# Retiming of the expert-query matmuls on TensorE and their ScalarE evacuations inside the PEER row loop

A Trainium2 kernel in raw Bass, reviewed for correctness before it was run.

## The reference

~~~python
import math
import jax, jax.numpy as jnp
from jax import lax
import numpy as np
D_MODEL = 1024
BATCH = 1
SEQ = 256
DEPTH = 1
HEAD_DIM = 64
D_MIX = D_MODEL
MOBA_HEADS = 8
MOBA_BLOCK = 256
MOBA_TOPK = 3
DIFF_HEADS = 4
DIFF_V_DIM = 2 * HEAD_DIM
Q_BLOCK = 128
MOBA_W = MOBA_HEADS * HEAD_DIM
DIFF_QK_W = DIFF_HEADS * 2 * HEAD_DIM
DIFF_V_W = DIFF_HEADS * DIFF_V_DIM
PROJ_COLS = 3 * MOBA_W + 2 * DIFF_QK_W + DIFF_V_W
SPLITS = (MOBA_W, 2 * MOBA_W, 3 * MOBA_W, 3 * MOBA_W + DIFF_QK_W, 3 * MOBA_W + 2 * DIFF_QK_W)
PEER_HEADS = 8
PEER_N_KEYS = 128
PEER_N_EXPERTS = PEER_N_KEYS * PEER_N_KEYS
PEER_D_QUERY = 256
PEER_D_HALF = PEER_D_QUERY // 2
PEER_TOPK = 16
PEER_CHUNK = 128
RMS_EPS = 1e-6
kernel_name = 'hybrid_moba_diffattn_peer_layer'
def rms_norm(x, g):
    xf = x.astype(jnp.float32)
    y = xf * lax.rsqrt(jnp.mean(xf * xf, axis=-1, keepdims=True) + RMS_EPS)
    return (y * g.astype(jnp.float32)).astype(x.dtype)
def alibi_slopes(n):
    return jnp.asarray(2.0 ** (-8.0 * np.arange(1, n + 1) / n), dtype=jnp.float32)
def lambda_init_fn(layer):
    return 0.8 - 0.6 * math.exp(-0.3 * layer)
def split_heads(t, n, dh):
    b, s, _ = t.shape
    return t.reshape(b, s, n, dh).transpose(0, 2, 1, 3)
def moba_query_block(q_blk, idx, k_blocks, v_blocks, q_start, slopes):
    n_h, n_q, d = q_blk.shape
    kk = idx.shape[-1]
    scale = d ** -0.5
    pos_q = q_start + jnp.arange(n_q, dtype=jnp.int32)
    own = q_start // MOBA_BLOCK
    blk_off = jnp.arange(MOBA_BLOCK, dtype=jnp.int32)
    h_ix = jnp.arange(n_h)[:, None, None]
    k_sel = k_blocks[h_ix, idx]
    v_sel = v_blocks[h_ix, idx]
    pos_sel = idx[..., None] * MOBA_BLOCK + blk_off
    s_sel = jnp.einsum('hqd,hqkjd->hqkj', q_blk, k_sel).astype(jnp.float32) * scale
    s_sel = s_sel - slopes[:, None, None, None] * (pos_q[None, :, None, None] - pos_sel).astype(jnp.float32)
    s_sel = jnp.where((idx < own)[..., None], s_sel, -jnp.inf)
    k_own = lax.dynamic_index_in_dim(k_blocks, own, axis=1, keepdims=False)
    v_own = lax.dynamic_index_in_dim(v_blocks, own, axis=1, keepdims=False)
    dist_own = pos_q[:, None] - (own * MOBA_BLOCK + blk_off)[None, :]
    s_own = jnp.einsum('hqd,hjd->hqj', q_blk, k_own).astype(jnp.float32) * scale
    s_own = s_own - slopes[:, None, None] * dist_own.astype(jnp.float32)
    s_own = jnp.where(dist_own >= 0, s_own, -jnp.inf)
    s = jnp.concatenate([s_sel.reshape(n_h, n_q, kk * MOBA_BLOCK), s_own], axis=-1)
    p = jax.nn.softmax(s, axis=-1).astype(v_own.dtype)
    p_sel = p[..., :kk * MOBA_BLOCK].reshape(n_h, n_q, kk, MOBA_BLOCK)
    p_own = p[..., kk * MOBA_BLOCK:]
    return jnp.einsum('hqkj,hqkjd->hqd', p_sel, v_sel) + jnp.einsum('hqj,hjd->hqd', p_own, v_own)
def moba_attention(q, k, v):
    b, n_h, s, d = q.shape
    nb = -(-s // MOBA_BLOCK)
    kk = min(MOBA_TOPK, nb)
    pad = nb * MOBA_BLOCK - s
    k_blocks = jnp.pad(k, ((0, 0), (0, 0), (0, pad), (0, 0))).reshape(b, n_h, nb, MOBA_BLOCK, d)
    v_blocks = jnp.pad(v, ((0, 0), (0, 0), (0, pad), (0, 0))).reshape(b, n_h, nb, MOBA_BLOCK, d)
    k_mean = jnp.mean(k_blocks.astype(jnp.float32), axis=3)
    gate = jnp.einsum('bhsd,bhnd->bhsn', q.astype(jnp.float32), k_mean)
    pos = jnp.arange(s, dtype=jnp.int32)
    past = jnp.arange(nb, dtype=jnp.int32)[None, :] < (pos // MOBA_BLOCK)[:, None]
    gate = jnp.where(past, gate, -jnp.inf)
    _, sel = lax.top_k(gate, kk)
    nqb = s // Q_BLOCK
    q_r = q.reshape(b, n_h, nqb, Q_BLOCK, d).transpose(0, 2, 1, 3, 4)
    sel_r = sel.reshape(b, n_h, nqb, Q_BLOCK, kk).transpose(0, 2, 1, 3, 4)
    starts = jnp.arange(nqb, dtype=jnp.int32) * Q_BLOCK
    slopes = alibi_slopes(n_h)
    def per_batch(args):
        q_b, sel_b, kb, vb = args
        return lax.map(lambda a: moba_query_block(a[0], a[1], kb, vb, a[2], slopes), (q_b, sel_b, starts))
    out = lax.map(per_batch, (q_r, sel_r, k_blocks, v_blocks))
    return out.transpose(0, 1, 3, 2, 4).reshape(b, s, n_h * d)
def diff_attention(q1, q2, k1, k2, v, lam):
    b, n_h, s, d = q1.shape
    scale = d ** -0.5
    slopes = alibi_slopes(n_h)[:, None, None]
    outs = []
    for i in range(s // Q_BLOCK):
        s0, e = i * Q_BLOCK, (i + 1) * Q_BLOCK
        dist = (jnp.arange(s0, e)[:, None] - jnp.arange(e)[None, :]).astype(jnp.float32)
        bias = jnp.where(dist >= 0, -slopes * dist, -jnp.inf)
        a1 = jax.nn.softmax(jnp.einsum('bhqd,bhkd->bhqk', q1[:, :, s0:e], k1[:, :, :e]).astype(jnp.float32) * scale + bias, axis=-1)
        a2 = jax.nn.softmax(jnp.einsum('bhqd,bhkd->bhqk', q2[:, :, s0:e], k2[:, :, :e]).astype(jnp.float32) * scale + bias, axis=-1)
        a = (a1 - lam * a2).astype(v.dtype)
        outs.append(jnp.einsum('bhqk,bhkd->bhqd', a, v[:, :, :e]))
    return jnp.concatenate(outs, axis=2)
def peer_ffn(x, w_query, sub_keys, u, v):
    b, s, dm = x.shape
    xt = x.reshape(b * s // PEER_CHUNK, PEER_CHUNK, dm)
    def chunk(xc):
        q = (xc @ w_query).reshape(PEER_CHUNK, PEER_HEADS, 2, PEER_D_HALF)
        sc = jnp.einsum('chpd,hpnd->chpn', q, sub_keys).astype(jnp.float32)
        s1, i1 = lax.top_k(sc[:, :, 0], PEER_TOPK)
        s2, i2 = lax.top_k(sc[:, :, 1], PEER_TOPK)
        cand = (s1[..., :, None] + s2[..., None, :]).reshape(PEER_CHUNK, PEER_HEADS, PEER_TOPK * PEER_TOPK)
        cand_idx = (i1[..., :, None] * PEER_N_KEYS + i2[..., None, :]).reshape(PEER_CHUNK, PEER_HEADS, PEER_TOPK * PEER_TOPK)
        best, pos = lax.top_k(cand, PEER_TOPK)
        experts = jnp.take_along_axis(cand_idx, pos, axis=-1)
        g = jax.nn.softmax(best, axis=-1)
        u_sel = u[experts]
        v_sel = v[experts]
        h = jax.nn.gelu(jnp.einsum('cd,chkd->chk', xc, u_sel), approximate=False)
        act = (h.astype(jnp.float32) * g).astype(v_sel.dtype)
        return jnp.einsum('chk,chkd->cd', act, v_sel)
    return lax.map(chunk, xt).reshape(b, s, dm)
def setup_inputs(seed: int = 0) -> dict:
    key = jax.random.key(seed)
    ks = jax.random.split(key, 13)
    f32 = jnp.float32
    def nrm(k, shape, scale):
        return jax.random.normal(k, shape, f32) * scale
    def gain(k, shape):
        return 1.0 + 0.02 * jax.random.normal(k, shape, f32)
    return {
        'x': nrm(ks[0], (BATCH, SEQ, D_MODEL), 1.0),
        'norm1_g': gain(ks[1], (DEPTH, D_MODEL)),
        'w_in': nrm(ks[2], (DEPTH, D_MODEL, PROJ_COLS), D_MODEL ** -0.5),
        'moba_qk_norm_g': gain(ks[3], (DEPTH, 2, HEAD_DIM)),
        'diff_qk_norm_g': gain(ks[4], (DEPTH, 2, HEAD_DIM)),
        'diff_lambda': nrm(ks[5], (DEPTH, 4, HEAD_DIM), 0.1),
        'diff_subln_g': gain(ks[6], (DEPTH, DIFF_V_DIM)),
        'w_out': nrm(ks[7], (DEPTH, D_MIX, D_MODEL), D_MIX ** -0.5),
        'norm2_g': gain(ks[8], (DEPTH, D_MODEL)),
        'peer_w_query': nrm(ks[9], (DEPTH, D_MODEL, PEER_HEADS * PEER_D_QUERY), D_MODEL ** -0.5),
        'peer_sub_keys': nrm(ks[10], (DEPTH, PEER_HEADS, 2, PEER_N_KEYS, PEER_D_HALF), PEER_D_HALF ** -0.5),
        'peer_u': nrm(ks[11], (DEPTH, PEER_N_EXPERTS, D_MODEL), D_MODEL ** -0.5),
        'peer_v': nrm(ks[12], (DEPTH, PEER_N_EXPERTS, D_MODEL), 0.3),
    }
def reference(x, norm1_g, w_in, moba_qk_norm_g, diff_qk_norm_g, diff_lambda, diff_subln_g, w_out, norm2_g, peer_w_query, peer_sub_keys, peer_u, peer_v):
    b, s, _ = x.shape
    for l in range(DEPTH):
        lam_init = lambda_init_fn(l)
        h = rms_norm(x, norm1_g[l])
        proj = h @ w_in[l]
        mq, mk, mv, dq, dk, dv = jnp.split(proj, SPLITS, axis=-1)
        mq = rms_norm(split_heads(mq, MOBA_HEADS, HEAD_DIM), moba_qk_norm_g[l, 0])
        mk = rms_norm(split_heads(mk, MOBA_HEADS, HEAD_DIM), moba_qk_norm_g[l, 1])
        moba_out = moba_attention(mq, mk, split_heads(mv, MOBA_HEADS, HEAD_DIM))
        dq = rms_norm(dq.reshape(b, s, DIFF_HEADS, 2, HEAD_DIM).transpose(0, 2, 3, 1, 4), diff_qk_norm_g[l, 0])
        dk = rms_norm(dk.reshape(b, s, DIFF_HEADS, 2, HEAD_DIM).transpose(0, 2, 3, 1, 4), diff_qk_norm_g[l, 1])
        lam_p = diff_lambda[l].astype(jnp.float32)
        lam = jnp.exp(jnp.dot(lam_p[0], lam_p[1])) - jnp.exp(jnp.dot(lam_p[2], lam_p[3])) + lam_init
        diff_o = diff_attention(dq[:, :, 0], dq[:, :, 1], dk[:, :, 0], dk[:, :, 1], split_heads(dv, DIFF_HEADS, DIFF_V_DIM), lam)
        diff_o = rms_norm(diff_o, diff_subln_g[l]) * (1.0 - lam_init)
        diff_out = diff_o.transpose(0, 2, 1, 3).reshape(b, s, DIFF_V_W)
        x = x + jnp.concatenate([moba_out, diff_out], axis=-1) @ w_out[l]
        x = x + peer_ffn(rms_norm(x, norm2_g[l]), peer_w_query[l], peer_sub_keys[l], peer_u[l], peer_v[l])
    return x
_drawn_inputs = setup_inputs
def setup_inputs(seed=0):
    import zlib
    import numpy as np
    out = dict(_drawn_inputs(seed))
    spreads = {}
    factors = {'moba_qk_norm_g': 5.768, 'diff_qk_norm_g': 3.136, 'diff_subln_g': 3.366, 'norm2_g': 3.195}
    for name, (base, spread) in spreads.items():
        noise = np.random.default_rng([zlib.crc32(name.encode()), seed]).standard_normal(out[name].shape)
        drawn = base * np.exp(spread * noise) if base else spread * noise
        out[name] = __import__('jax').numpy.asarray(drawn.astype(out[name].dtype))
    for name, factor in factors.items():
        out[name] = (out[name] * factor).astype(out[name].dtype)
    return out
~~~

## The kernel before

This version passed the check below.

Parts that the change does not touch are left out, as marked.

~~~python
import math
from contextlib import ExitStack
import concourse.bass as bass
from concourse import mybir
F32 = mybir.dt.float32
F32R = mybir.dt.float32r
U32 = mybir.dt.uint32
BF16 = mybir.dt.bfloat16
ALU = mybir.AluOpType
ACT = mybir.ActivationFunctionType
AX = mybir.AxisListType
P = 128
SEQ = 256
D = 1024
HALVES = SEQ // P
KD = D // P
HEAD = 64
MOBA_HEADS = 8
DIFF_HEADS = 4
COLS = 512
TOPK = 16
PEER_HEADS = 8
N_KEYS = 128
HP = PEER_HEADS * 2
EPS = 1e-6
LAM_INIT = 0.8 - 0.6 * math.exp(-0.3 * 0)
MASKED = -1.0e30
REMOVED = -3.0e38
W_LOADS = 4
W_PARTS = 3
CHUNK = 4 * COLS
PROJ_CHUNKS = 12
SBUF_END = 229344
CAND_ROWS = 17
BLOCK_ORDER = [3, 4, 0, 1, 5, 2]
QK_TURN = {0: 0, 1: 1, 2: 2, 3: 3}
QK_TENSOR = [2, 3, 0, 1]
INSTANCES = MOBA_HEADS + 2 * DIFF_HEADS
U_RING = 10
V_RING = 11
V_START = 13
WIDER = 104
WQ_ALONE = 4
DIAG_RING = 8
GROUP = 4
LAG = 8
ADDED_ROWS = (246, 248, 250, 252, 254)
UNITS = HALVES * PEER_HEADS
GATHERS = UNITS * TOPK
LATE = 10 * TOPK
LOOP_END = 15 * TOPK
GROUPS = GATHERS // GROUP
UNIT_GROUPS = TOPK // GROUP
EIGHT = TOPK // 2
PROBS = 9
PROBS_BANK = [2, 2, 3, 5, 5, 0, 1, 0, 1]
MIXES_READY = {0: 1, 3: 2, 4: 3}
MIX_AFTER = {0: 0, 4: 1, 6: 4}
D_VALUES = [1, 5]
M_VALUES = [3, 9]
M_EXPS = [4, 12]
SK_BANK = [5, 7, 7, 5]
G1, GQK, GSUB = 0, 8, 12
N_GAINS = 13
LATE_GAINS = N_GAINS - KD
def layer(nc, x, norm1_g, w_in, moba_g, diff_g, diff_lambda, subln_g, w_out, norm2_g, w_query, sub_keys,
          peer_u, peer_v, out):
    keep = ExitStack()
    base = (nc.sbuf_base + 31) // 32 * 32
    class Region:
        def __init__(self, at, end=None):
            self.at = at
            self.end = end
        def put(self, name, shape, dt=F32):
            t = nc.alloc_sbuf_tensor_at(name, shape, dt, offset=self.at)
            size = 2 if dt == BF16 else 4
            for n in shape[1:]:
                size *= n
            self.at += (size + 31) // 32 * 32
            assert self.end is None or self.at <= self.end
            return t
    whole = Region(base)
    ident = whole.put("ident", [P, P])
    gains = whole.put("gains", [P, N_GAINS])
    g2_row = whole.put("g2_row", [P, D])
    rows_at = whole.at
    g1_rows = whole.put("g1_rows", [KD, P])
    gain_rows = whole.put("gain_rows", [LATE_GAINS, P])
    lam_in = whole.put("lam_in", [P, 4 * HEAD])
    lam_prod = whole.put("lam_prod", [P, 2, HEAD])
    rows_end = whole.at
    tiny = {}
    qk_sums_at = whole.at
    for name in ("qk_ss", "qk_ms", "qk_sd", "qk_rs"):
        tiny[name] = whole.put("t_" + name, [P, 64])
    qk_sums_end = whole.at
    for name, n in (("ssq", 2), ("ms", 2), ("sd", 2), ("rstd", 2), ("dots", 2), ("edots", 2), ("lam", 2),
                    ("nmax", 32), ("sums", 32),
                    ("rsum", 32), ("rlam", 8), ("d_ss", 8), ("d_ms", 8), ("d_sd", 8), ("d_rs", 8),
                    ("ssq2", 4), ("ms2", 2), ("sd2", 2), ("rstd2", 2), ("ssq2s", 2), ("unused", 2)):
        tiny[name] = whole.put("t_" + name, [P, n])
    qT = whole.put("qT", [P, 2, P])
    iota16 = whole.put("iota16", [P, TOPK, TOPK], BF16)
    key_val = whole.put("key_val", [P, 2, 2, TOPK])
    key_idx = whole.put("key_idx", [P, 2, 2, TOPK], U32)
    cand = whole.put("cand", [P, CAND_ROWS * 8])
    best = whole.put("best", [P, 2, TOPK])
    pos = whole.put("pos", [P, 2, TOPK], U32)
    key_idb = whole.put("key_idb", [P, 2, TOPK], BF16)
    pos_u = whole.put("pos_u", [P, 2, TOPK], U32)
    pos_b = whole.put("pos_b", [P, 3, TOPK], BF16)
    match = whole.put("match", [P, 2, TOPK, TOPK], BF16)
    pair_idx = whole.put("pair_idx", [P, 2, TOPK])
    expert = whole.put("expert", [P, UNITS, TOPK], U32)
    gexp = whole.put("gexp", [P, UNITS, TOPK])
    gsum = whole.put("gsum", [P, 2, UNITS])
    gate = whole.put("gate", [P, 2, TOPK])
    h_dot = whole.put("h_dot", [P, 4, TOPK])
    h_gelu = whole.put("h_gelu", [P, 4, TOPK])
    act_w = whole.put("act_w", [P, 4, TOPK])
    def block_of(size):
        at = whole.at
        whole.at += size
        assert whole.at <= SBUF_END
        return at
    K = 1024
    xn_at = block_of(16 * K)
    wh_at = block_of(24 * K)
    wl_at = block_of(24 * K)
    wr_at = block_of(32 * K)
    qk_at = block_of(4 * K)
    sq_at = block_of(4 * K)
    skt_at = block_of(8 * K)
    scaled_at = block_of(8 * K)
    bias_at = block_of(8 * K)
    v_at = block_of(8 * K)
    x_at = block_of(8 * K)
    qt_at = block_of(8 * K)
    kt_at = block_of(8 * K)
    normed_at = block_of(4 * K)
    e_at = block_of(8 * K)
    mixed_at = block_of(2 * K)
    probs_at = block_of(4 * K)
    skn_at = block_of(8 * K)
    over = Region(xn_at)
    xn_hi = over.put("xn_hi", [P, KD, SEQ], F32R)
    xn_lo = over.put("xn_lo", [P, KD, SEQ], F32R)
    w_hi = Region(wh_at).put("w_hi", [P, W_PARTS, 4, COLS], F32R)
    w_lo = Region(wl_at).put("w_lo", [P, W_PARTS, 4, COLS], F32R)
    w_raw = Region(wr_at).put("w_raw", [P, W_LOADS, CHUNK])
    qk_raw = Region(qk_at).put("qk_raw", [P, HALVES, COLS])
    squares = Region(sq_at).put("squares", [P, 2, COLS])
    skT = Region(skt_at).put("skT", [P, HP, N_KEYS])
    scaled = Region(scaled_at).put("scaled", [P, HALVES, D])
    bias_t = Region(bias_at).put("bias_t", [P, MOBA_HEADS, SEQ])
    v_sb = Region(v_at).put("v_sb", [P, 2, HALVES, COLS])
    x_sb = Region(x_at).put("x_sb", [P, HALVES, D])
    over = Region(qt_at)
    qt = [over.put(f"qt{h}", [P, 2, 4, P]) for h in range(HALVES)]
    kt = Region(kt_at).put("kt", [P, 2, 4, SEQ])
    normed = Region(normed_at).put("normed", [P, 2, COLS])
    soft = Region(e_at).put("soft", [P, 4, COLS])
    mixed = Region(mixed_at).put("mixed", [P, COLS])
    probsT = Region(probs_at).put("probsT", [P, 2, COLS])
    sk_nat = Region(skn_at).put("sk_nat", [P, HP, P])
    mixT = [Region(skt_at + 4 * K).put("mixT0", [P, KD, P]), Region(xn_at).put("mixT1", [P, KD, P])]
    featT = [Region(normed_at).put("featT0", [P, KD, P]), Region(xn_at + 4 * K).put("featT1", [P, KD, P])]
    scores0 = Region(qk_at).put("scores0", [P, 4, 2, N_KEYS])
    scores1 = Region(bias_at).put("scores1", [P, PEER_HEADS, 2, N_KEYS])
    diag = Region(sq_at).put("diag", [P, DIAG_RING, P])
    wq_at = {0: wh_at, 1: wl_at, **{4 + i: wr_at + 8 * K * i for i in range(4)}}
    wq = {i: [(0, Region(at).put(f"wq{i}", [P, KD, 2 * P]))] for i, at in wq_at.items() if i <= WQ_ALONE}
# ... lines 173 to 208 left out
    with keep:
        xg = keep.enter_context(nc.psum_tensor("xg", [P, 2, COLS], F32))
        xg_row = xg[:, :, :].rearrange("p c n -> p (c n)")
        in_xg = {6: xg[:, 0, :], 4: xg[:, 1, :]}
        ps = [in_xg[i] if i in in_xg else keep.enter_context(nc.psum_tensor(f"bank{i}", [P, COLS], F32)) for i in range(8)]
        def sem(name):
            return keep.enter_context(nc.semaphore(name))
# ... lines 216 to 306 left out
        def query_event(e):
            return divmod(e, HP)
        def multiplied(n):
            return n - sum(r < n for r in ADDED_ROWS)
# ... lines 311 to 315 left out
        def w_source(j):
            if j >= PROJ_CHUNKS:
                kh, c = divmod(j - PROJ_CHUNKS, 2)
                m, kh = w_out, 1 - kh
            else:
                w, kh = divmod(j, 2)
                m, c = w_in, BLOCK_ORDER[w]
            return m[0, kh * COLS:(kh + 1) * COLS, c * COLS:(c + 1) * COLS].rearrange("(k p) n -> p k n", p=P)
        def instance(n):
            if n < MOBA_HEADS:
                return 0, n // 2, HEAD * (n % 2)
            i, j = divmod(n - MOBA_HEADS, 2)
            return 1, i, HEAD * j
        def batch(b):
            h, at = (0, b) if b < 4 else (1, b - 4)
            wide = 4 // (h + 1)
            pair, r = divmod(at, 2)
            diff = pair < DIFF_HEADS // wide
            first = MOBA_HEADS + 2 * wide * pair + r if diff else 2 * (wide * pair - DIFF_HEADS) + r
# ... lines 335 to 399 left out
        def _(pool):
# ... lines 401 to 422 left out
            def gather_u(n):
                u, s = divmod(n, TOPK)
                need(pool, u_used, n - U_RING + 1)
                pool.indirect_dma_start(u_row(n)[:, :], None, peer_u[0],
                                        bass.IndirectOffsetOnAxis(ap=expert[:, u, s:s + 1], axis=0))\
                    .then_inc(u_landed[n % U_RING], 16)
            def gather_v(n):
                u, s = divmod(n, TOPK)
                if n == LATE:
                    pool.wait_ge(query_done, HALVES * HP)
# ... lines 433 to 468 left out
        def _(act):
# ... lines 470 to 587 left out
                    act.wait_ge(dots_ready, 2)
                    act.activation(tiny["edots"][:, :], tiny["dots"][:, :], ACT.Exp).then_inc(edots_ready, 1)
                    exponentials(0)
                    exponentials(1)
                    qkT_evac(4)
                    qkT_evac(5)
                if j == 9:
                    qkT_evac(6)
                    qkT_evac(7)
                if j == 10:
                    exponentials(2)
                    exponentials(3)
            d_squares(0)
            d_deviation(0)
            group_copy(5, 0)
            probs_evac(1)
            probs_evac(2)
            mixT_evac(0, 1)
            mixT_evac(0, 0)
            exponentials(4)
            exponentials(5)
            def x2_squares(h, c):
                act.wait_ge(x2_done if h else x2_scaled, 2 * h + c + 1)
                unread = scaled[:, 1, c * COLS:(c + 1) * COLS] if h else squares[:, c, :]
                act.activation(unread, ps[x2_bank(h, c)][:, :], ACT.Square,
                               accum_out=tiny["ssq2"][:, 2 * h + c:2 * h + c + 1]).then_inc(ssq_done, 1)
            def x2_deviation(h):
                act.wait_ge(ms_ready, h + 2)
                act.activation(tiny["sd2"][:, h:h + 1], tiny["ms2"][:, h:h + 1], ACT.Sqrt).then_inc(sd_ready, 1)
            def feat_evac(h, quad):
                act.wait_ge(featT_done, 2 * h + quad + 1)
                act.activation(featT[h][:, 4 * quad:4 * quad + 4, :].rearrange("p k t -> p (k t)"), ps[2 + quad][:, :],
                               ACT.Copy).then_inc(featT_ready[0], 1)
            def scores_evac(e):
                h, hp = query_event(e)
                act.wait_ge(scores_done, e + 1)
                act.wait_ge(rstd2_ready, h + 1)
                i, a = divmod(hp, 2)
                if h == 0:
                    need(act, expert_ready, i - 3)
                to = (scores0[:, i % 4, a, :], scores1[:, i, a, :])[h]
                act.activation(to, ps[2 + e % 2][:, 0:P], ACT.Copy, scale=tiny["rstd2"][:, h:h + 1]).then_inc(scores_ready, 1)
            def query_evac(e):
                act.wait_ge(query_done, e + 1)
                if e >= 2:
                    act.wait_ge(scores_done, e - 1)
                act.activation(qT[:, e % 2, :], ps[2 + e % 2][:, 0:P], ACT.Copy).then_inc(query_ready, 1)
            x2_squares(0, 0)
            feat_evac(0, 0)
            skT_evac(0)
            x2_squares(0, 1)
            x2_deviation(0)
            query_evac(0)
            scores_evac(0)
            query_evac(1)
            scores_evac(1)
            act.wait_ge(featT_done, 2)
            for c in range(2):
                act.activation(scaled[:, 0, c * COLS:(c + 1) * COLS], ps[x2_bank(0, c)][:, :], ACT.Copy).then_inc(x2_kept, 1)
            act.wait_ge(late_v_done, 1)
            act.activation(v_sb[:, 0, 1, :], ps[5][:, :], ACT.Copy, scale=tiny["rstd"][:, 1:2]).then_inc(copied, 1)
            skT_evac(1)
            exponentials(6)
            exponentials(7)
            query_evac(2)
            query_evac(3)
            scores_evac(2)
            scores_evac(3)
            probs_evac(3)
            skT_evac(2)
            skT_evac(3)
            probs_evac(4)
            exponentials(8)
            exponentials(9)
            probs_evac(5)
            probs_evac(6)
            def gate_exp(u):
                act.wait_ge(gexp_in, u + 1)
                act.activation(gexp[:, u, :], gexp[:, u, :], ACT.Exp).then_inc(gexp_done, 1)
            def gelu(g):
                u, s = divmod(g * GROUP, TOPK)
                act.wait_ge(u_used, (g + 1) * GROUP)
                act.activation(h_gelu[:, u % 4, s:s + GROUP], h_dot[:, u % 4, s:s + GROUP], ACT.Gelu).then_inc(gelu_done, 1)
            def diagonal(n):
                u, s = divmod(n, TOPK)
                m = multiplied(n)
                need(act, v_used, m - DIAG_RING + 1)
                act.activation(diag[:, m % DIAG_RING, :], ident[:, :], ACT.Copy, scale=act_w[:, u % 4, s:s + 1])\
                   .then_inc(diag_ready, 1)
            gate_exp(0)
            d_squares(1)
            exponentials(10)
            exponentials(11)
            probs_evac(7)
            probs_evac(8)
            d_deviation(1)
            for g in range(GROUPS + 1):
                if g < GROUPS:
                    gelu(g)
                if g == 11:
                    x2_deviation(1)
                if g:
                    act.wait_ge(act_ready, g)
                    for n in range((g - 1) * GROUP, g * GROUP):
                        if n not in ADDED_ROWS:
                            diagonal(n)
                        if n == 9:
                            mixT_evac(1, 1)
                            mixT_evac(1, 0)
                        if n == 25:
                            x2_squares(1, 0)
                            x2_squares(1, 1)
                        if n == 56:
                            feat_evac(1, 0)
                            feat_evac(1, 1)
                        u, at = divmod(n - 2, TOPK)
                        if u == 0:
                            if at == 4:
                                query_evac(4)
                            if at == 6:
                                query_evac(5)
                            if at == 7:
                                scores_evac(4)
                            if at == 9:
                                scores_evac(5)
                        if 0 <= u <= 4:
                            e = 2 * (u + 3)
                            if at == 10:
                                query_evac(e)
                            if at == 12:
                                query_evac(e + 1)
                            if at == 13:
                                scores_evac(e)
                            if at == 15:
                                scores_evac(e + 1)
                        u, at = divmod(n, TOPK)
                        if 5 <= u <= 8:
                            e = HP + 4 * (u - 5) + at // 4
                            if at % 4 == 1:
                                query_evac(e)
                            if at % 4 == 3:
                                scores_evac(e)
                        if n == GATHERS // 2 + DIAG_RING:
                            for c in range(2):
                                act.activation(y_rows[0][:, c * COLS:(c + 1) * COLS], ps[y_bank(0, c)][:, :], ACT.Copy)\
                                   .then_inc(y_ready[0], 1)
                if g % UNIT_GROUPS == 2 and 1 <= (g + 2) // UNIT_GROUPS < UNITS:
                    gate_exp((g + 2) // UNIT_GROUPS)
        @block.vector
        def _(dve):
            steps = [0]
            def mark(ins):
                steps[0] += 1
                ins.then_inc(dve_step, 1)
                return steps[0]
            def link(ins):
                dve.wait_ge(dve_step, mark(ins))
            def w_rest(j):
                dve.wait_ge(w_hi_done, j + 1)
                dve.tensor_tensor(w_lo[:, j % W_PARTS, :, :].rearrange("p k n -> p (k n)"), w_raw[:, j % W_LOADS, :],
                                  w_hi[:, j % W_PARTS, :, :].rearrange("p k n -> p (k n)").bitcast(F32), ALU.subtract)\
                   .then_inc(w_lo_done, 1)
            def w_rest_first(part):
                dve.wait_ge((w_hi_first, w_hi_done)[part], 1)
                dve.tensor_tensor(w_lo[:, 0, 2 * part:2 * part + 2, :].rearrange("p k n -> p (k n)"),
                                  w_raw[:, 0, part * 2 * COLS:(part + 1) * 2 * COLS],
                                  w_hi[:, 0, 2 * part:2 * part + 2, :].rearrange("p k n -> p (k n)").bitcast(F32), ALU.subtract)\
                   .then_inc((w_lo_first, w_lo_done)[part], 1)
            def xn_rest(pair):
                dve.wait_ge(xn_hi_done, pair + 1)
                for i in range(2):
                    k = 2 * pair + i
                    src, hi = ps[4 + pair][:, i * SEQ:(i + 1) * SEQ], xn_hi[:, k, :].bitcast(F32)
                    ins = dve.scalar_tensor_tensor(xn_lo[:, k, :], src, gains[:, G1 + k:G1 + k + 1], hi, ALU.mult, ALU.subtract)
                ins.then_inc(xn_lo_done, 1)
            w_rest_first(0)
            xn_rest(0)
            w_rest_first(1)
            for pair in range(1, 4):
                xn_rest(pair)
            w_rest(1)
            def lam_dots():
                dve.wait_ge(lam_loaded, 16)
                for i in range(2):
                    dve.tensor_tensor_reduce(out=lam_prod[:, i, :], in0=lam_in[:, 2 * i * HEAD:(2 * i + 1) * HEAD],
                                             in1=lam_in[:, (2 * i + 1) * HEAD:(2 * i + 2) * HEAD], scale=1.0, scalar=0.0,
                                             op0=ALU.mult, op1=ALU.add, accum_out=tiny["dots"][:, i:i + 1])\
                       .then_inc(dots_ready, 1)
            def bias_and_max(b):
                h, wide, diff, first = batch(b)
                dve.wait_ge(logits_done, b + 1)
                head = first - MOBA_HEADS - b % 2 + 1 if diff else first
                for t, cols in enumerate(soft_cols(b)):
                    c = h * INSTANCES + first + 2 * t
                    ins = dve.tensor_tensor_reduce(out=soft[:, b % 4, cols], in0=ps[batch_bank(b)][:, cols],
                                                   in1=bias_t[:, head + 2 * t, P - h * P:SEQ], scale=-1.0, scalar=-REMOVED,
                                                   op0=ALU.add, op1=ALU.min, accum_out=tiny["nmax"][:, c:c + 1])
                ins.then_inc(nmax_ready, 1)
            def mix_diff(b):
                h, wide, diff, first = batch(b)
                c = h * INSTANCES + first
                dve.wait_ge(exp_done, b + 2)
                need(dve, probsT_done, MIX_AFTER[b])
                link(dve.reciprocal(tiny["rsum"][:, c:c + 2 * wide], tiny["sums"][:, c:c + 2 * wide]))
                r = 4 * h + (first - MOBA_HEADS) // 2
                link(dve.tensor_scalar(tiny["rlam"][:, r:r + wide], tiny["rsum"][:, c + 1:c + 2 * wide:2], tiny["lam"][:, 1:2],
                                       None, ALU.mult))
                cols = soft_cols(b)
                for t in range(wide):
                    second = soft[:, (b + 1) % 4, cols[t]]
                    at = mark(dve.tensor_scalar(second, second, tiny["rlam"][:, r + t:r + t + 1], None, ALU.mult))
                dve.wait_ge(dve_step, at)
                for t in range(wide):
                    ins = dve.scalar_tensor_tensor(mixed[:, cols[t]], soft[:, b % 4, cols[t]],
                                                   tiny["rsum"][:, c + 2 * t:c + 2 * t + 1], soft[:, (b + 1) % 4, cols[t]],
                                                   ALU.mult, ALU.subtract)
                ins.then_inc(mixed_ready, 1)
            def d_mean(h):
                dve.wait_ge(d_sq_done, h + 1)
                link(dve.tensor_reduce(tiny["d_ss"][:, 4 * h:4 * h + 4], scaled[:, h, 0:COLS].rearrange("p (h d) -> p h d", d=P),
                                       AX.X, ALU.add))
                dve.tensor_scalar(tiny["d_ms"][:, 4 * h:4 * h + 4], tiny["d_ss"][:, 4 * h:4 * h + 4], 1.0 / P, EPS,
                                  ALU.mult, ALU.add).then_inc(d_ms_ready, 1)
            def d_scale(h):
                dve.wait_ge(d_sd_ready, h + 1)
                link(dve.reciprocal(tiny["d_rs"][:, 4 * h:4 * h + 4], tiny["d_sd"][:, 4 * h:4 * h + 4]))
                dve.tensor_tensor(scaled[:, h, COLS:D].rearrange("p (h d) -> p h d", d=P),
                                  ps[7][:, :].rearrange("p (h d) -> p h d", d=P),
                                  tiny["d_rs"][:, 4 * h:4 * h + 4].unsqueeze(2).to_broadcast([P, DIFF_HEADS, P]),
                                  ALU.mult).then_inc(mix_ready, 1)
            def moba_scale(h):
                c = h * INSTANCES
                dve.wait_ge(exp_done, M_EXPS[h])
                link(dve.reciprocal(tiny["rsum"][:, c:c + MOBA_HEADS], tiny["sums"][:, c:c + MOBA_HEADS]))
                dve.wait_ge(values_done, M_VALUES[h])
                dve.tensor_tensor(scaled[:, h, 0:COLS].rearrange("p (h d) -> p h d", d=HEAD),
                                  ps[5][:, :].rearrange("p (h d) -> p h d", d=HEAD),
                                  tiny["rsum"][:, c:c + MOBA_HEADS].unsqueeze(2).to_broadcast([P, MOBA_HEADS, HEAD]),
                                  ALU.mult).then_inc(mix_ready, 1)
            for j in range(PROJ_CHUNKS):
                w = j // 2
                turn = QK_TURN.get(w - 1) if j % 2 == 0 else None
                if j == 6:
                    dve.wait_ge(bias_ready, 1)
                    bias_and_max(0)
                    bias_and_max(1)
                if turn is not None:
                    cols = slice(16 * turn, 16 * turn + 16)
                    dve.wait_ge(sq_done, turn + 1)
                    link(dve.tensor_reduce(tiny["qk_ss"][:, cols], squares[:, :, :].rearrange("p a (h d) -> p (a h) d", d=HEAD),
                                           AX.X, ALU.add))
                    dve.tensor_scalar(tiny["qk_ms"][:, cols], tiny["qk_ss"][:, cols], 1.0 / HEAD, EPS, ALU.mult, ALU.add)\
                       .then_inc(qk_ms_ready, 1)
                if j + 2 < PROJ_CHUNKS:
                    w_rest(j + 2)
                if j == 0:
                    dve.wait_ge(ssq_done, 2)
                    dve.tensor_scalar(tiny["ms"][:, :], tiny["ssq"][:, :], 1.0 / D, EPS, ALU.mult, ALU.add).then_inc(ms_ready, 1)
                if j == 1:
                    dve.wait_ge(sd_ready, 1)
                    dve.reciprocal(tiny["rstd"][:, :], tiny["sd"][:, :]).then_inc(rstd_ready, 1)
                    lam_dots()
                if turn is not None:
                    dve.wait_ge(qk_sd_ready, turn + 1)
# ... lines 852 to 926 left out
            def top_keys(u, read=None):
                h, i = divmod(u, PEER_HEADS)
                r2 = u % 2
                score = [(scores0[:, i % 4, a, :], scores1[:, i, a, :])[h] for a in range(2)]
# ... lines 931 to 989 left out
            def dots(first, count):
                for n in range(first, first + count):
                    u, s = divmod(n, TOPK)
                    row = u_row(n)
                    dve.wait_ge(u_landed[n % U_RING], 16 * (n // U_RING + 1))
# ... lines 995 to 997 left out
            def weights(g):
                u, s = divmod(g * GROUP, TOPK)
                if g % UNIT_GROUPS == 0:
                    dve.wait_ge(gexp_done, u + 1)
# ... lines 1002 to 1033 left out
            for g in range(2, GROUPS):
# ... lines 1035 to 1048 left out
                if g == 12:
                    x2_rstd(1)
                u, at = divmod(g - 2, UNIT_GROUPS)
                if 0 < u and at < 3 and u + 2 < UNITS:
                    route(u + 2, at)
# ... lines 1054 to 1059 left out
            for k, n in enumerate(ADDED_ROWS):
                u, s = divmod(n, TOPK)
                row, weight = v_row(n)[:, :], act_w[:, u % 4, s:s + 1]
                dve.wait_ge(act_ready, n // GROUP + 1)
# ... lines 1064 to 1073 left out
            dve.wait_ge(v_added, len(ADDED_ROWS) + 1)
            u, s = divmod(last, TOPK)
            v_here(dve, last)
            dve.scalar_tensor_tensor(y_rows[1][:, right], v_row(last)[:, right], act_w[:, u % 4, s:s + 1], added[:, right],
# ... lines 1078 to 1081 left out
        def _(pe):
# ... lines 1083 to 1139 left out
            for j in range(PROJ_CHUNKS):
                w, kh = divmod(j, 2)
                if j != 0:
                    pe.wait_ge(w_hi_done if j == 1 else w_lo_done, j + 1)
# ... lines 1144 to 1241 left out
            def key_scores(e):
                h, hp = query_event(e)
                pe.wait_ge(query_ready, e + 1)
                mm(ps[2 + e % 2][:, 0:P], qT[:, e % 2, :], skT[:, hp, :], start=True, stop=True).then_inc(scores_done, 1)
            def query(e):
                h, hp = query_event(e)
                i, c = divmod(hp, 2)
                if c == 0 and i <= WQ_ALONE:
                    pe.wait_ge(wq_loaded[i], 16 * len(wq[i]))
                elif c == 0:
                    pe.wait_ge(wq_rest_loaded, 16)
                if e >= 2:
                    pe.wait_ge(scores_ready, e - 1)
                for k in range(KD):
                    if e == 0 and k % 4 == 0:
                        pe.wait_ge(featT_ready[k // 4], 1)
                    if e == 1 and k == 5:
                        key_scores(0)
                    ins = mm(ps[2 + e % 2][:, 0:P], wq_block(i, k, c), featT[h][:, k, :],
                             start=k == 0, stop=k == KD - 1)
                ins.then_inc(query_done, 1)
            def head_queries(i):
                query(2 * i)
                query(2 * i + 1)
                if i:
                    key_scores(2 * i)
                key_scores(2 * i + 1)
            x2_transposes(0, 0)
            pe.wait_ge(sk_loaded, 16)
            key_transposes(0)
            x2_transposes(0, 1)
            head_queries(0)
            pe.wait_ge(skT_ready, 1)
            chunk_products(PROJ_CHUNKS - 2, 1, 5)
            chunk_products(PROJ_CHUNKS - 1, 1, 5).then_inc(late_v_done, 1)
            pe.wait_ge(nmax_ready, 5)
            logits(6)
            pe.wait_ge(nmax_ready, 6)
            logits(7)
            key_transposes(1)
            head_queries(1)
            pe.wait_ge(copied, 12)
            mixed_transposes(3)
            pe.wait_ge(skT_ready, 2)
            key_transposes(2)
            pe.wait_ge(nmax_ready, 7)
            logits(8)
            pe.wait_ge(nmax_ready, 8)
            logits(9)
            pe.wait_ge(skT_ready, 3)
            values(3, 4)
            key_transposes(3)
            pe.wait_ge(skT_ready, 4)
            mixed_transposes(4)
            values(4, 6)
            pe.wait_ge(probsT_ready, 5)
            pe.wait_ge(nmax_ready, 9)
            soft_transposes(5, 8)
            pe.wait_ge(nmax_ready, 10)
            soft_transposes(6, 9)
            pe.wait_ge(probsT_ready, 6)
            logits(10)
            pe.wait_ge(probsT_ready, 7)
            logits(11)
            values(5, 8)
            values(6, 9)
            pe.wait_ge(nmax_ready, 11)
            soft_transposes(7, 10)
            pe.wait_ge(nmax_ready, 12)
            soft_transposes(8, 11)
            values(7, 10)
            values(8, 11)
            pe.wait_ge(x2_kept, 2)
            pe.wait_ge(probsT_ready, PROBS)
            for c in range(2):
                mm(ps[y_bank(0, c)][:, :], ident[:, :], scaled[:, 0, c * COLS:(c + 1) * COLS], start=True, stop=True)\
                    .then_inc(x2_moved, 1)
            def out_step(step):
                if step == 0:
                    x_into(0)
                elif step < 5:
                    out_product(1, 0, 1, step - 1)
                elif step == 5:
                    pe.wait_ge(mixT_ready, 4)
                    x_into(1)
                elif step < 10:
                    out_product(1, 1, 1, step - 6)
                else:
                    out_product(1, (step - 10) // 4, 0, (step - 10) % 4)
            def row_product(n):
                m = multiplied(n)
                h = n // (GATHERS // 2)
                for c in range(2 if n < GATHERS - 1 else 1):
                    ins = mm(ps[y_bank(h, c)][:, :], diag[:, m % DIAG_RING, :],
                             v_row(n)[:, c * COLS:(c + 1) * COLS],
                             start=False, stop=True, skip_group_check=True)
                ins.then_inc(v_used, 1)
            for n in range(LATE):
                u, at = divmod(n, TOPK)
                pe.wait_ge(diag_ready, n + 1)
                v_here(pe, n)
                row_product(n)
                if n == 8:
                    mix_transposes(1, 1)
                    mix_transposes(1, 0)
                if n == 11:
                    pe.wait_ge(mixT_ready, 3)
                if 11 <= n <= 15:
                    out_step(n - 11)
                if 16 <= n <= 22:
                    for step in range(2 * n - 27, min(2 * n - 25, 18)):
                        out_step(step)
                if n == 52:
                    pe.wait_ge(scores_ready, 12)
                    x2_transposes(1, 0)
                    x2_transposes(1, 1)
                if n == 57:
                    pe.wait_ge(featT_ready[0], 3)
                if n == 4:
                    query(4)
                if n == 6:
                    query(5)
                if n == 7:
                    key_scores(4)
                if n == 9:
                    key_scores(5)
                if u <= 4:
                    e = 2 * (u + 3)
                    if at == 10:
                        query(e)
                    if at == 12:
                        query(e + 1)
                    if at == 13:
                        key_scores(e)
                    if at == 15:
                        key_scores(e + 1)
                if 5 <= u <= 8:
                    e = HP + 4 * (u - 5) + at // 4
                    if at % 4 == 0:
                        query(e)
                    if at % 4 == 2:
                        key_scores(e)
            with pe.Fori(0, LOOP_END - LATE, TOPK) as done:
                for n in range(LATE, LATE + TOPK):
                    pe.wait_ge(diag_ready, done + (n + 1))
                    pe.wait_ge(v_landed[v_place[n]], done + 16 * v_turn[n])
                    row_product(n)
            for n in range(LOOP_END, GATHERS):
                if n not in ADDED_ROWS:
                    pe.wait_ge(diag_ready, multiplied(n) + 1)
                    v_here(pe, n)
                    row_product(n)
_INS = ['x', 'norm1_g', 'w_in', 'moba_qk_norm_g', 'diff_qk_norm_g', 'diff_lambda', 'diff_subln_g', 'w_out', 'norm2_g',
        'peer_w_query', 'peer_sub_keys', 'peer_u', 'peer_v']
def kernel(**inputs):
    import numpy as _np
    import concourse.bacc as _bacc
    from concourse import mybir as _mybir
    from concourse.bass_utils import run_bass_kernel_spmd as _run
    nc = _bacc.Bacc("TRN2", target_bir_lowering=False, num_devices=1)
    arrays, args = {}, []
    for name in _INS:
        a = _np.ascontiguousarray(inputs[name])
        arrays[f"in_{name}_dram"] = a
        args.append(nc.dram_tensor(f"in_{name}_dram", a.shape, _mybir.dt.from_np(a.dtype), kind="ExternalInput").ap())
    args.append(nc.dram_tensor("out_0_dram", (1, SEQ, D), _mybir.dt.float32, kind="ExternalOutput").ap())
    layer(nc, *args)
    r = _run(nc, [arrays], core_ids=[0])
    return r.results[0]["out_0_dram"]
~~~

## The change

The row loop interleaves the gated sum of gathered expert rows with the query and key-score products of later heads. The change issues each head's two query products two rows earlier on TensorE for units 3 to 7, and key scores one row later for the second half. It moves the matching ScalarE evacuations to six rows behind through `EVAC_LAG`. ScalarE can then keep building diagonals ahead of TensorE instead of stopping for a query that has only just been issued.

~~~diff
--- before.py
+++ after.py
@@ -43,8 +43,9 @@
 WQ_ALONE = 4
 DIAG_RING = 8
 GROUP = 4
 LAG = 8
+EVAC_LAG = 6
 ADDED_ROWS = (246, 248, 250, 252, 254)
 UNITS = HALVES * PEER_HEADS
 GATHERS = UNITS * TOPK
 LATE = 10 * TOPK
@@ -709,22 +710,22 @@
                             if at == 7:
                                 scores_evac(4)
                             if at == 9:
                                 scores_evac(5)
+                        u, at = divmod(n - EVAC_LAG, TOPK)
                         if 0 <= u <= 4:
                             e = 2 * (u + 3)
+                            if at == 8:
+                                query_evac(e)
                             if at == 10:
-                                query_evac(e)
-                            if at == 12:
                                 query_evac(e + 1)
                             if at == 13:
                                 scores_evac(e)
                             if at == 15:
                                 scores_evac(e + 1)
-                        u, at = divmod(n, TOPK)
                         if 5 <= u <= 8:
                             e = HP + 4 * (u - 5) + at // 4
-                            if at % 4 == 1:
+                            if at % 4 == 0:
                                 query_evac(e)
                             if at % 4 == 3:
                                 scores_evac(e)
                         if n == GATHERS // 2 + DIAG_RING:
@@ -1366,11 +1367,11 @@
                 if n == 9:
                     key_scores(5)
                 if u <= 4:
                     e = 2 * (u + 3)
+                    if at == 8:
+                        query(e)
                     if at == 10:
-                        query(e)
-                    if at == 12:
                         query(e + 1)
                     if at == 13:
                         key_scores(e)
                     if at == 15:
@@ -1378,9 +1379,9 @@
                 if 5 <= u <= 8:
                     e = HP + 4 * (u - 5) + at // 4
                     if at % 4 == 0:
                         query(e)
-                    if at % 4 == 2:
+                    if at % 4 == 3:
                         key_scores(e)
             with pe.Fori(0, LOOP_END - LATE, TOPK) as done:
                 for n in range(LATE, LATE + TOPK):
                     pe.wait_ge(diag_ready, done + (n + 1))
~~~

## The check

The check is the build for the chip, then a run in the instruction-level simulator with its race detector on. The run must end, and the outputs must be finite and agree with the reference within bounds. The ways it can end:

A. it passes
B. a data race: two accesses to the same memory (SBUF, PSUM or DRAM) that nothing orders, a PSUM bank conflict among them
C. a semaphore race: a wait that different increments can meet, or an increment or clear that is not ordered with a wait and can change what the wait sees
D. deadlock or hang: instructions wait on each other for ever, whether the build finds the cycle, the simulator stops, or the run times out
E. NaN or inf turns up in an output or on the way
F. wrong values: finite, but they differ from the reference by more than the check allows
G. a read of memory that was never written or still holds another tile's data, or an access out of bounds
H. the build refuses the kernel: no space, an operand or instruction that the hardware rules do not allow, or a check of the builder such as low-precision accumulation
I. the chip stops the program with an error

## The review, before the run

**Query/score handshake.** `query(e)` waits `scores_ready >= e-1`, and `key_scores(e)` waits `query_ready >= e+1`. `query_evac(e)` waits `query_done >= e+1` and `scores_done >= e-1`. These cover reuse of `ps[2 + e % 2]` and `qT[:, e % 2, :]` among queries and scores, wherever they are placed.

**Order of increments.** On TensorE, `query(6)` at n=8 now precedes `key_scores(5)` at n=9. Of the evacuations it needs only `scores_evac(4)`, which ScalarE runs at n=9. `query_done` and `scores_done` each still count in order of e. On ScalarE, e=14/15 finish at n=83/85 before e=16 starts at 86. The last evacuation is at n=149, so every event is issued.

**TensorE against ScalarE, deadlock.** `diagonal(n)` needs only `v_used >= n-7`, so ScalarE may run eight rows ahead.
- `key_scores(e)` at 16u+13 waits for the evacuation at 16u+14, whose diagonal needs row 16u+6. This is safe.
- In the second half, `key_scores` at 4K+3 waits for ScalarE at 4K+6, which needs row 4K-2. This is safe.
- At n=52 the wait `scores_ready, 12` is met by `scores_evac(11)`, now at ScalarE n=53, which needs row 45. This is safe.

**VectorE against ScalarE.** For units i = 3..7, `scores_evac(2i+1)` moves from n=16i-31 to n=16i-27. It therefore follows `act_ready >= 4i-6` instead of 4i-7. VectorE starts `route(i, 0)` in its iteration g=4i-6. If `weights(g-1)` precedes the route there, the wait can be met with no slack. If the weights lag further or follow the route, the two engines block each other at unit 3. Those lines are not shown; this is the main alternative outcome.

**Other users of banks 2 and 3.** This place deserves the least trust. At n=52 TensorE runs `x2_transposes(1, 0)` and `x2_transposes(1, 1)`. Their results are read by `feat_evac(1, quad)` from `ps[2 + quad]`, on ScalarE at `if n == 56`, after `diagonal(56)`. TensorE's guard for that read is `if n == 57: pe.wait_ge(featT_ready[0], 3)`.

Before the change, the next query, `query(12)` (u=3), ran at 16·3+10 = 58, behind the guard. Now `if at == 8: query(e)` puts it at 16·3+8 = 56, one row ahead of the guard. It writes `ps[2 + 12 % 2][:, 0:P]`, which is bank 2 on all partitions, with `start=True`.

The waits in front of that write are:
- `diag_ready >= 57`, given by `diagonal(56)`, which ScalarE issues before `feat_evac(1, 0)`;
- the landing of V row 56;
- `wq_rest_loaded`;
- `scores_ready >= 11`, already met because n=52 waited for 12.

None of these follows the ScalarE read of bank 2. ScalarE's own `featT_done` wait orders the read after the transposes, but not before this later overwrite. The read of `ps[2]` and the write by `query(12)` are therefore unordered. They share a bank and all quadrants. The Trainium skill's PSUM page says such cross-engine access needs a semaphore by bank and quadrant. If the write wins, the first 128 columns of the transposed second-half features are also lost.

`query(13)` at n=58 is behind the guard, so bank 3 is safe.

**Destinations.** `scores0[:, i % 4]` is protected by `need(act, expert_ready, i - 3)`. `scores1` has one slot per head. `featT[1]` is first read at n=80, after the guard. `rstd2_ready >= 2` is still waited for before the second half's scores.

**Shapes, dtypes, numerics, space.** No operand, tile or allocation changes. Only positions in the instruction streams move.

Chances: A 4%, B 70%, C 2%, D 19%, E 1%, F 2%, G 1%, H 0.5%, I 0.5%.

Forecast: B

## The result

The version failed with a data race.

~~~text
PsumBankConflict: PSUM bank conflict (core 0): PE WRITE(bank2) and the earlier Activation READ(bank2) both use PSUM bank 4, partitions 0-31, and nothing orders them: the earlier instruction is Activation instruction #224 and engine PE is only synchronized with Activation instructions through #223. Two engines may not access one 2048-byte PSUM bank within the same 32-partition quadrant at the same time, reads included and whether or not their bytes overlap (here partitions 0-127 on Activation and 0-127 on PE): the bank is one single-ported RAM per partition and the hardware does not arbitrate. On trn2 the NEFF runs to completion and NRT reports TRAINIUM_NC_ERROR_TYPE_PSUM_COLLISION (NRT_EXEC_COMPLETED_WITH_ERR, code 1004), a colliding read can return corrupted data and a colliding Activation or DVE write is mostly dropped; measured for every pairing of a PE write, an Activation read or write and a DVE read or write in one block, clean across quadrants and across banks. Order the two with a semaphore wait, or put them on different banks. (neuron-cc's scheduler fences such pairs, in a pass concourse does not run; Tile serializes the accesses to each PSUM bank.)
Prior Instruction I-2798 : ACT Activation wait:S[featT_done]>=3 out=[dt.float32@featT1_123_set:[[1024, 128], [1, 512]]] in=[dt.float32@bank2_set:[[512, 128], [1, 512]], 0, 1, 0] func=ActivationFunctionType.Copy  update:S[featT_ready_low]++1
Current Instruction I-6273 :  PE Matmult wait:S[scores_ready]>=11 out=[dt.float32@bank2_set:[[512, 128], [1, 128]]] in=[dt.float32@featT0_122_set:[[1024, 128], [1, 128]], dt.float32@wq_rest_130_set+256:[[6144, 128], [1, 128]]] start_tensor_calc=True stop_tensor_calc=False tile_size=(128, 128) tile_position=(0, 0) 
~~~

## The repair

A later version passed the same check. Against the failing version:

~~~diff
--- before.py
+++ after.py
@@ -39,18 +39,19 @@
 U_RING = 10
 V_RING = 11
 V_START = 13
 WIDER = 104
 WQ_ALONE = 4
 DIAG_RING = 8
 GROUP = 4
 LAG = 8
 EVAC_LAG = 6
+QUERY_AT = [(8, 10), (8, 10), (8, 10), (10, 12), (8, 10)]
 ADDED_ROWS = (246, 248, 250, 252, 254)
 UNITS = HALVES * PEER_HEADS
 GATHERS = UNITS * TOPK
 LATE = 10 * TOPK
 LOOP_END = 15 * TOPK
 GROUPS = GATHERS // GROUP
 UNIT_GROUPS = TOPK // GROUP
 EIGHT = TOPK // 2
 PROBS = 9
@@ -708,21 +709,21 @@
                             if at == 6:
                                 query_evac(5)
                             if at == 7:
                                 scores_evac(4)
                             if at == 9:
                                 scores_evac(5)
                         u, at = divmod(n - EVAC_LAG, TOPK)
                         if 0 <= u <= 4:
                             e = 2 * (u + 3)
-                            if at == 8:
+                            if at == QUERY_AT[u][0]:
                                 query_evac(e)
-                            if at == 10:
+                            if at == QUERY_AT[u][1]:
                                 query_evac(e + 1)
                             if at == 13:
                                 scores_evac(e)
                             if at == 15:
                                 scores_evac(e + 1)
                         if 5 <= u <= 8:
                             e = HP + 4 * (u - 5) + at // 4
                             if at % 4 == 0:
                                 query_evac(e)
@@ -1362,21 +1363,21 @@
                     query(4)
                 if n == 6:
                     query(5)
                 if n == 7:
                     key_scores(4)
                 if n == 9:
                     key_scores(5)
                 if u <= 4:
                     e = 2 * (u + 3)
-                    if at == 8:
+                    if at == QUERY_AT[u][0]:
                         query(e)
-                    if at == 10:
+                    if at == QUERY_AT[u][1]:
                         query(e + 1)
                     if at == 13:
                         key_scores(e)
                     if at == 15:
                         key_scores(e + 1)
                 if 5 <= u <= 8:
                     e = HP + 4 * (u - 5) + at // 4
                     if at % 4 == 0:
                         query(e)
~~~

## Which parts matter

Each of these was run through the same check:

- only the part of the repair at lines 48 to 48 (from `ADDED_ROWS = (246, 248, 250, 252, 254)`) of the failing version: failed with a data race, as before
- the repair without its part at lines 717 to 719 (from `if at == 8:`) of the failing version: passed the check
- the repair without its part at lines 1371 to 1373 (from `if at == 8:`) of the failing version: failed with a data race, as before

## Why

**The fault.** On TensorE the query products share `ps[2 + e % 2]` with the transposes of the second half's features. At `if n == 52:` TensorE runs `x2_transposes(1, 0)` and `x2_transposes(1, 1)`. ScalarE reads the results with `feat_evac(1, 0)` and `feat_evac(1, 1)` at `if n == 56:`, from `ps[2 + quad]`. What keeps TensorE from reusing those banks too early is `if n == 57:` followed by `pe.wait_ge(featT_ready[0], 3)`.

The counting of that wait is sound. In the ScalarE code shown, `feat_evac(0, 0)`, `feat_evac(1, 0)` and `feat_evac(1, 1)` each add one to `featT_ready[0]`, so 3 means that both late reads are over.

Before the change `query(12)` (u = 3) stood at `at == 10`, which is n = 3·16 + 10 = 58, after the guard. The change put it at `at == 8`, n = 56, one row in front of the guard.

**How the message comes about.** The TensorE instruction waits `S[scores_ready]>=11`. That is `e - 1` with e = 12, so it is the first matmul of `query(12)`. The ScalarE instruction waits `S[featT_done]>=3`, which is `2 * h + quad + 1` for `feat_evac(1, 0)`.

At n = 56 TensorE has waited for `diag_ready` 57, which `diagonal(56)` gives. In ScalarE's order `diagonal(56)` stands directly before `feat_evac(1, 0)`. This fits "only synchronized with Activation instructions through #223" while the read is #224, though the message does not name #223. The wait for `scores_ready` 11 is older still, since n = 52 already waited for 12. TensorE may therefore write `ps[2]` while ScalarE is reading it. `query(13)`, moved from n = 60 to n = 58, stayed behind the guard.

**The repair.** `QUERY_AT = [(8, 10), (8, 10), (8, 10), (10, 12), (8, 10)]` keeps the earlier issue for four heads and returns unit u = 3 to 10 and 12. What cures the race is its use on TensorE, `if at == QUERY_AT[u][0]:` before `query(e)`. `query(12)` is again at n = 58, so the wait at n = 57 orders the ScalarE read before the write. That is a real semaphore order and does not merely silence the checker.

The runs decide which part counts:
- The table alone changes nothing, and the race stays.
- With the TensorE part left out, the race stays.
- With the ScalarE part left out, the version passes. `query_evac(12)` then stands at n = 6 + 48 + 8 = 62 and still waits for `query_done` 13. The ScalarE part only keeps the evacuation six rows behind the query.

`EVAC_LAG`, the other ScalarE moves and the later second-half `key_scores` all remain in the passing version, so none of them alone causes the failure.

**What is not settled.** The TensorE part moves `query(12)` and `query(13)` together; moving only `query(12)` was not run. By the code, placing it at `at == 9` would also do, because the guard precedes the `u <= 4` block within row 57; not run. Moving the guard and `feat_evac` earlier instead was also not run. No printed run shows whether the values would have been wrong.

## On a chip

Yes, it could do harm on a chip. By the Trainium skill's PSUM page, a TensorE write that overlaps a ScalarE read of one bank and quadrant raises a collision, the run ends with status 1004, and the read can return wrong data; by the code, if the write lands first, the first 128 columns of that bank's transposed features are lost even without an overlap. Whether the two really meet depends on timing that nothing shown measures, since the missing order does no harm only when `feat_evac(1, 0)` happens to finish first.

## The review in hindsight

The review named the fault and the letter. The deciding step was to look for other users of `ps[2]` and `ps[3]` after finding the query and score handshake sound, and then to turn `at == 8` with u = 3 into row 56 and compare it with the guard at row 57. It then listed the waits of row 56 in front of `query(12)` and found that the newest one on ScalarE, `diag_ready >= 57`, comes from the instruction before the read. The message has the same shape: synchronized through #223, read at #224.

By the code it was also right that `query(13)` at n = 58 was safe, behind the guard; no passing run shows it there, since the repair moves it back to n = 60.

Its main alternative, a deadlock between VectorE and ScalarE at unit 3, was left open because the order of `weights` and `route` is in lines not shown. The passing version keeps the same `scores_evac` positions and `EVAC_LAG`, so that block does not occur there.

## What to carry to other kernels

When an instruction is moved earlier in one engine's stream, list every wait it passes or newly stands in front of, including waits that belong to another phase using the same PSUM bank. Turn unit and offset into absolute trip numbers for each unit, because here one unit of five crossed the guard and the others did not. A wait on an instruction just before the reader in the other engine's queue does not cover the reader; check that the increment waited for comes from the read itself or from something that completes after it, and that the wait stands before the bank is written again.
